# A change to a kernel

A Trainium2 kernel in raw Bass. Each change is traced through the code before it is run; then its result is given, and at the end why.

## The inputs

From the reference program:

~~~python
D_MODEL = 1024
BATCH = 1
SEQ = 256
DEPTH = 2
DEC_BATCH = 8
DEC_SEQ = 1
PAST_LEN = 2048
PAGE_SIZE = 128
MIX_WIDTH = D_MODEL
BRANCH = MIX_WIDTH // 4
S5_CH = 16
S5_GROUPS = BRANCH // S5_CH
S5_STATE = 64
HG_HEADS = 4
HG_DK = BRANCH // HG_HEADS
HG_DV = BRANCH // HG_HEADS
GLA_HEADS = 4
GLA_DK = BRANCH // (2 * GLA_HEADS)
GLA_DV = BRANCH // GLA_HEADS
GLA_LOWRANK = 16
GLA_TAU = 16.0
RET_HEADS = 4
RET_DK = BRANCH // (2 * RET_HEADS)
RET_DV = BRANCH // RET_HEADS
GATED_CHUNK = 16
RET_CHUNK = 64
ROPE_BASE = 10000.0
EPS = 1e-6
SPLIT_WIDTHS = (BRANCH, BRANCH,
                BRANCH, BRANCH, BRANCH, BRANCH,
                GLA_HEADS * GLA_DK, GLA_HEADS * GLA_DK, BRANCH, GLA_LOWRANK, BRANCH,
                RET_HEADS * RET_DK, RET_HEADS * RET_DK, BRANCH, BRANCH)
N_IN = sum(SPLIT_WIDTHS)
kernel_name = 'hybrid_s5_hgrn2_gla_retnet_step'
~~~

The reference program's inputs, by name, type and shape:

~~~text
x_prompt: float32 [1, 256, 1024]
x_sample: float32 [8, 1, 1024]
state_s5_re: float32 [2, 8, 16, 64]
state_s5_im: float32 [2, 8, 16, 64]
state_hgrn: float32 [2, 8, 4, 64, 64]
state_gla: float32 [2, 8, 4, 32, 64]
state_ret: float32 [2, 8, 4, 32, 64]
norm_w: float32 [2, 1024]
final_norm_w: float32 [1024]
w_in: float32 [2, 1024, 3088]
w_out: float32 [2, 1024, 1024]
s5_lam_re: float32 [2, 16, 64]
s5_lam_im: float32 [2, 16, 64]
s5_log_step: float32 [2, 16]
s5_b_re: float32 [2, 16, 64, 16]
s5_b_im: float32 [2, 16, 64, 16]
s5_c_re: float32 [2, 16, 16, 64]
s5_c_im: float32 [2, 16, 16, 64]
s5_d: float32 [2, 256]
s5_w_glu: float32 [2, 256, 256]
hgrn_lb_logits: float32 [2, 256]
hgrn_norm_w: float32 [2, 256]
gla_w_gate_up: float32 [2, 16, 128]
gla_b_gate: float32 [2, 128]
gla_norm_w: float32 [2, 256]
ret_norm_w: float32 [2, 256]
~~~

## The kernel

This version passes the check below. Parts that the changes do not touch are left out, as marked.

~~~python
from contextlib import ExitStack
from math import factorial
import numpy as np
import concourse.bass as bass
# ... lines 5 to 11 stand in the diff
DEPTH = 2
D = 1024
KT = D // P
TP = 256
NS = 8
TT = TP + NS
NCH = 25
NZ = 8
NP = NCH - NZ
BL = 32
NB = TP // BL
NL = 5
SL = 4
SC = TP // SL
# ... lines 26 to 35 stand in the diff
TWO_PI = 6.283185
GELU_A, GELU_C = 0.044715, 0.7978845608028654
(C_LR, C_F0, C_F1, C_Q0, C_Q1, C_GQ, C_GK, C_I0, C_I1, C_GV0, C_GV1,
 C_RQ, C_RK, C_RV0, C_RV1, C_U0, C_U1) = range(NP)
CHUNKS = [2048, 768, 896, 512, 640, 1536, 1664, 1024, 1152, 1792, 1920, 2320, 2448, 2576, 2704, 0, 128,
          256, 384, 1280, 1408, 2064, 2192, 2832, 2960]
(Q_NORM, Q_FINAL, Q_LOGIT, Q_GLAB, Q_HEADG, Q_S5D, Q_LR, Q_LI, Q_LS, Q_END) = np.cumsum(
    [0, DEPTH * KT, KT, DEPTH * 2, DEPTH, DEPTH * 6, DEPTH * S5T, DEPTH * S5T, DEPTH * S5T,
     DEPTH * S5T]).tolist()
_CW = [("m64", 2), ("m32", 4), ("m32q", 4), ("m2", 2), ("gamma", 1), ("mult", NPW + SC),
       ("reset", TT), ("ident", P), ("rot", P),
# ... lines 47 to 95 left out
    mask = np.zeros((P, NL, 64), np.int32)
    for lev in range(NL):
        h = 1 << lev
        right = np.array([x for x in range(P) if (x // h) % 2 == 1])
        mask[:, lev, :] = (p[:, None] // (2 * h) == right[None, :] // (2 * h)) & ((p[:, None] // h) % 2 == 0)
    return big, mask
def build(nc, xt, w_in, w_out, par_d, s5m, w_glu, w_up, s5_in, hg_in, gla_in, ret_in, cst, msk,
          y_out, s5p_out, hgp_out, glap_out, retp_out, s5s_out, hgs_out, glas_out, rets_out):
    with ExitStack() as ctx:
        def sb(name, *shape, dt=F32):
            return ctx.enter_context(nc.sbuf_tensor(name, [P, *shape], dt))
# ... lines 107 to 117 stand in the diff
        ones_d = sb("ones_d", P)
        qv = sb("qv", 8, TT)
        q3, qk = zs[:, 0:3, :], zs[:, 3:6, :]
        gates = sb("gates", 6, TT)
        x3, tl = gates[:, 0:3, :], gates[:, 3:6, :]
        k3 = sb("k3", 3, TT)
        eb = sb("eb", 3, TT)
        ke = sb("ke", 3, TT)
        u = sb("u", 2, TT)
        lr_t, rstd = u[:, 0, :], u[:, 1, :]
        v = sb("v", 6, TT)
# ... lines 129 to 158 left out
        LS = DEPTH * S5T
# ... lines 160 to 180 left out
        sr = sb("sr", S5T, SC + NS)
        si = sb("si", S5T, SC + NS)
        s5i = sb("s5i", DEPTH, 2, S5T, NS)
# ... lines 184 to 191 left out
        wup = sb("wup", DEPTH, P)
        glu = rqm
        pr = [ctx.enter_context(nc.psum_tensor(f"pr{i}", [P, 512], F32)) for i in range(3)]
        wk = ctx.enter_context(nc.psum_tensor("wk", [P, 5, 512], F32))
        def c(name):
            return cs[:, CW[name][0]:CW[name][1]]
        x_in = [sem(f"x_in{i}") for i in range(2)]
        par_in, small_in = sem("par_in"), sem("small_in")
        cst_in = [sem(f"cst_in{i}") for i in range(4)]
        w_in_sem = [sem(f"w_slot{i}") for i in range(RING)]
        wup_in, angles_ready = sem("wup_in"), sem("angles_ready")
        wg_in = sem("wg_in")
        s5m_in = sem("s5m_in")
        state_out = sem("state_out")
        s5s_used, s5f_ready, r2_used = (sem(n) for n in ("s5s_used", "s5f_ready", "r2_used"))
# ... lines 207 to 214 stand in the diff
            sem(n) for n in ("rot_done", "rsc_done", "y_done", "vb_done", "o_done", "rst_done", "so_done", "glu_done"))
        mean_done, var_done, out_done, gtr_done, kt_done = (
            sem(n) for n in ("mean_done", "var_done", "out_done", "gtr_done", "kt_done"))
        act_step, sq_ready, rstd_ready, chunk_evac, l_ready, k3_ready, eb_ready, lexp_ready, tr_evac = (
            sem(n) for n in ("act_step", "sq_ready", "rstd_ready", "chunk_evac", "l_ready", "k3_ready", "eb_ready", "lexp_ready", "tr_evac"))
        gtr_evac, sin_ready, y_evac, tanh_ready, glu_tanh, osq_ready, ors_ready, lb_act, lb2_act = (
            sem(n) for n in ("gtr_evac", "sin_ready", "y_evac", "tanh_ready", "glu_tanh", "osq_ready", "ors_ready", "lb_act", "lb2_act"))
        dve_step, h_ready, t_ready, ls_ready, b_ready, de_ready, ld_ready, ql_ready, att_ready, lvl_used = (
            sem(n) for n in ("dve_step", "h_ready", "t_ready", "ls_ready", "b_ready", "de_ready", "ld_ready", "ql_ready", "att_ready", "lvl_used"))
        lb_ready, ph_ready, tab_ready, tmat_ready, u_ready, s5v_used, s_ready, ke_ready, qv_ready = (
            sem(n) for n in ("lb_ready", "ph_ready", "tab_ready", "tmat_ready", "u_ready", "s5v_used", "s_ready", "ke_ready", "qv_ready"))
        s3_ready, rqm_ready, attr_ready, kvb_ready, ss_ready, tin_ready, yg_ready, qm_ready, vb_used, ym_ready = (
            sem(n) for n in ("s3_ready", "rqm_ready", "attr_ready", "kvb_ready", "ss_ready", "tin_ready", "yg_ready", "qm_ready", "vb_used", "ym_ready"))
        o_ready, mean_used, mix_ready, out_used, fin_ready, st_ready, lm_ready, zero_ready = (
            sem(n) for n in ("o_ready", "mean_used", "mix_ready", "out_used", "fin_ready", "st_ready", "lm_ready", "zero_ready"))
        pool_step, bb_ready, ca_ready, fs_ready, vd_ready, q4_ready, s5s_part, set_ready = (
            sem(n) for n in ("pool_step", "bb_ready", "ca_ready", "fs_ready", "vd_ready", "q4_ready", "s5s_part", "set_ready"))
        def chain(eng, steps):
            last = [None, {}]
            def step(ins, signal=None):
                s = signal if signal is not None else steps
                n = last[1].get(s.name, 0) + 1
                last[1][s.name] = n
                ins.then_inc(s, 1)
                last[0] = (s, n)
            def settle():
                eng.wait_ge(*last[0])
# ... lines 242 to 247 left out
        def ring_free(eng, layer, i):
# ... lines 249 to 253 left out
            if i < NCH:
                eng.wait_ge(chunk_evac, layer * NCH + i + 1)
            elif i < NCH + 2:
                eng.wait_ge(mean_used, layer * 2 + i - NCH + 1)
            elif i < NCH + 8:
                t = i - NCH - 2
                eng.wait_ge(ors_ready, layer * 8 + t + (1 if t < 4 else 2))
            else:
                eng.wait_ge(out_used, layer * KT + i - NCH - 8 + 1)
        def half_used(eng, j):
            if j < 0:
                return
            before, i = divmod(j // 2, NCH + KT)
            if j % 2 == 0:
                eng.wait_ge(half_done, j // 2 + 1)
            elif i < NCH:
                eng.wait_ge(proj_done, before * NCH + i + 1)
# ... lines 271 to 280 stand in the diff
        @block.sync
        def _(sp):
            def const(i):
                part = slice(CST_AT[i], CST_AT[i + 1])
                sp.dma_start(cs[:, part], cst[:, part]).then_inc(cst_in[i], 16)
            for i in range(2):
                half = slice(KT // 2 * i, KT // 2 * (i + 1))
                sp.dma_start(x[:, half, :], xt[:, half, :]).then_inc(x_in[i], 16)
            use = 0
# ... lines 290 to 297 stand in the diff
                for i in range(NCH):
                    chunk(w_in[layer, i])
                    if layer == 0 and i == 1:
                        sp.dma_start(wup[0:16, :, :], w_up).then_inc(wup_in, 16)
                        sp.dma_start(s5m_t[:, :, :, :], s5m[0]).then_inc(s5m_in, 16)
                    if layer == 0 and i == 3:
                        const(1)
                    if layer == 0 and i == 5:
                        sp.dma_start(s5i[:, :, :, :, :], s5_in).then_inc(small_in, 16)
                        sp.dma_start(masks[:, :, :], msk).then_inc(small_in, 16)
                    if layer == 0 and i in (7, 9):
                        const(2 if i == 7 else 3)
                    if i == 11:
                        if layer:
                            sp.wait_ge(state_out, 16 * 8 * layer)
                            sp.wait_ge(so_done, layer)
                        sp.dma_start(ss[:, 0:2, :, :], hg_in[layer]).then_inc(ss_in, 16)
                        sp.dma_start(ss[:, 2, :, :], gla_in[layer]).then_inc(ss_in, 16)
                        sp.dma_start(ss[:, 3, :, :], ret_in[layer]).then_inc(ss_in, 16)
                    if i == NCH - 3:
                        sp.wait_ge(bb_ready, layer + 1)
                        sp.wait_ge(ca_ready, layer + 1)
                        sp.dma_start(wg, w_glu[layer]).then_inc(wg_in, 16)
                for i in range(KT):
                    chunk(w_out[layer, i])
                    if i == 3 and layer + 1 < DEPTH:
                        sp.wait_ge(glu_done, layer + 1)
                        sp.dma_start(s5m_t[:, :, :, :], s5m[layer + 1]).then_inc(s5m_in, 16)
                    if i == 4:
                        sp.wait_ge(s5f_ready, layer + 1)
                        sp.wait_ge(s3_ready, layer + 1)
                        sp.wait_ge(ss_ready, layer + 1)
                        sp.wait_ge(st_ready, layer + 1)
                    if i >= 4:
# ... lines 332 to 334 left out
                                  (glas_out[layer], ss[:, 2, :, :]), (rets_out[layer], ss[:, 3, :, :]))
                        for dst, src in states[2 * (i - 4):2 * (i - 4) + 2]:
                            sp.dma_start(dst, src).then_inc(state_out, 16)
            sp.wait_ge(state_out, 16 * 8 * DEPTH)
            for k in range(0, KT, 2):
                sp.wait_ge(fin_ready, k + 2)
                sp.dma_start(y_out[:, k:k + 2, :], h[:, k:k + 2, :]).then_inc(out_sem, 16)
            sp.wait_ge(out_sem, 16 * KT // 2)
        @block.tensor
        def _(pe):
# ... lines 345 to 361 stand in the diff
                    pe.wait_ge(sum_ready, n)
                    nc.tensor.matmul(wk[:, 0, 0:TT], ones_d[:, :], h[:, 0, :], start=True, stop=False)
                    pe.wait_ge(sq_ready, n * KT + KT)
                    nc.tensor.matmul(wk[:, 0, 0:TT], ones_d[:, :], h[:, KT - 1, :], start=False, stop=True).then_inc(ms_done, 1)
                    return
                for k in range(KT):
                    pe.wait_ge(sq_ready, k + 1)
                    mm = nc.tensor.matmul(wk[:, 0, 0:TT], ones_d[:, :], h[:, k, :], start=(k == 0), stop=(k == KT - 1))
                mm.then_inc(ms_done, 1)
            def project(layer, i):
                product(layer, i, proj_done, 2 * layer if i == 0 else None)
# ... lines 373 to 378 left out
            def s5_turn(layer):
                pe.wait_ge(bb_ready, layer + 1)
                pe.wait_ge(attr_ready, layer + 1)
                for r in range(4):
                    for n in range(4):
                        src = (bb_re, bb_im)[r // 2][:, 4 * (r % 2) + n, :, :]
                        mm = nc.tensor.transpose(wk[:, r, P * n:P * n + P], src.rearrange("p j c -> p (j c)"), c("ident"))
                    mm.then_inc(gtr_done, 1)
            def s5_response(layer):
                pe.wait_ge(ca_ready, layer + 1)
                pe.wait_ge(tr_evac, layer * 6 + 6)
                for s in range(S5T):
                    for n, (b, ca) in enumerate(((bb_re, ca_re), (bb_im, ca_im))):
                        mm = nc.tensor.matmul(wk[32 * (s // 4):32 * (s // 4) + 32, 4, P * (s % 4):P * (s % 4) + P], b[:, s, 0, :],
                                              ca[:, s, 0:SL, :].rearrange("p j c -> p (j c)"),
                                              start=(n == 0), stop=(n == 1))
                mm.then_inc(kt_done, 1)
            def s5_inputs(layer):
                pe.wait_ge(u_ready, layer + 1)
                pe.wait_ge(gtr_evac, layer * 4 + 4)
                for n in range(2):
                    for s in range(S5T):
                        a = (NS + SC) * (s % 4)
                        mm = nc.tensor.matmul(wk[:, 2 * n + s // 4, a:a + NS + SC], gtr[:, n, s, :], ub[:, s, 0:NS + SC],
                                              start=True, stop=True)
                mm.then_inc(s5v_done, 1)
            def s5_outputs(layer, n):
# ... lines 406 to 411 left out
                for s in range(4 * n, 4 * n + 4):
# ... lines 413 to 416 left out
                    mm = nc.tensor.matmul(dst, ca_im[:, s, 1:NPW, :].rearrange("p j c -> p (j c)"), si[:, s, :],
                                          start=False, stop=True)
                mm.then_inc(y_done, 1)
            def diagonal(layer):
# ... lines 421 to 424 left out
                for t in range(2):
                    nc.tensor.matmul(wk[:, t, 0:TP], c("mean64"), qk[:, t, 0:TP], start=True, stop=True)
                    mm = nc.tensor.matmul(wk[:, t, TP:2 * TP], c("pair")[64 * t:64 * t + 64, :], qk[64 * t:64 * t + 64, 2, 0:TP], start=True, stop=True)
                mm.then_inc(diag_done, 1)
            def level(layer, n):
# ... lines 430 to 433 left out
                for blk in range(2):
                    S, T = slice(P * blk, P * blk + P), slice(64 * blk, 64 * blk + 64)
# ... lines 436 to 439 left out
                    mm = nc.tensor.matmul(wk[:, bank + 1, TP * blk:TP * blk + TP], dl[n % 3][:, 2, S], ql[n % 2][:, 4:8, T],
                                          start=True, stop=True)
                mm.then_inc(lvl_done, 1)
            def turn(layer, r, tiles):
# ... lines 444 to 448 left out
                for n, t in enumerate(tiles):
                    mm = nc.tensor.transpose(wk[:, 4, P * n:P * n + P], t, c("ident"))
                mm.then_inc(tr_done, 1)
            def block_states(layer):
# ... lines 453 to 456 left out
                for blk in range(2):
                    for j in range(4):
# ... lines 459 to 464 left out
                        for hd in range(4):
                            mm = nc.tensor.matmul(wk[32 * hd:32 * hd + 32, j, (3 * blk + 2) * 64:(3 * blk + 2) * 64 + 64],
# ... lines 467 to 469 left out
                mm.then_inc(kv_done, 1)
            def rotate(layer):
                pe.wait_ge(chunk_evac, layer * NCH + C_RK + 1)
                pe.wait_ge(lvl_used, layer * NL + 4)
                for n in range(2):
                    mm = nc.tensor.matmul(wk[:, 2 + n, 0:TT], c("rot"), r2[:, n, :], start=True, stop=True)
                mm.then_inc(rot_done, 1)
            def ret_scores(layer):
                pe.wait_ge(rqm_ready, layer + 1)
                pe.wait_ge(s3_ready, layer + 1)
                for hd in range(4):
                    rows = slice(64 * (hd // 2), 64 * (hd // 2) + 64)
                    nc.tensor.matmul(wk[:, hd, 0:TP], r2[rows, 1, 0:P], rqm[rows, hd % 2, 0:TP], start=True, stop=True)
                    mm = nc.tensor.matmul(wk[:, hd, TP:384], r2[rows, 1, P:TP], rqm[rows, hd % 2, P:TP], start=True, stop=True)
                mm.then_inc(rsc_done, 1)
            def sample_v(layer, n):
                pe.wait_ge(vd_ready, layer * 3 + n + 1)
                if n == 0:
                    pe.wait_ge(s5v_used, layer + 1)
                    for t in range(2):
                        mm = nc.tensor.matmul(wk[:, t, :], c("mean64"), vd[:, t, :], start=True, stop=True)
                else:
                    for t in range(2):
                        mm = nc.tensor.matmul(wk[:, 1 + n, :], c(("sel_a", "sel_b")[t]), vd[:, t, :],
                                              start=(t == 0), stop=(t == 1))
                mm.then_inc(vb_done, 1)
            def gated_outputs(layer, kind):
# ... lines 497 to 500 left out
                for t in range(2):
                    for hh in range(2):
# ... lines 503 to 509 left out
                        for b in range(1, NB):
                            st = s3[:, t if kind == 0 else 2, b, :]
                            q = qm[:, 4 * kind + 2 * t + hh, BL * b:BL * b + BL]
                            mm = nc.tensor.matmul(wk[rows, kind, TP * t + BL * b:TP * t + BL * b + BL], st, q,
                                                  start=False, stop=(t == 1 and b == NB - 1), skip_group_check=True)
                mm.then_inc(o_done, 1)
            def ret_outputs(layer):
                for t in range(2):
                    for hh in range(2):
# ... lines 519 to 521 left out
                        mm = nc.tensor.matmul(wk[rows, 2, TP * t + P:TP * t + TP], vt[:, 1, 4 + t, rows],
                                              attr[:, 2 * t + hh, TP:384], start=False, stop=(t == 1), skip_group_check=True)
                mm.then_inc(o_done, 1)
                for blk in range(2):
                    mm = nc.tensor.matmul(wk[:, 3, 0:TP], krt[:, blk, :],
                                          vt[:, blk, 4:6, :].rearrange("p a c -> p (a c)"), start=(blk == 0), stop=(blk == 1))
                mm.then_inc(rst_done, 1)
            def sample_outputs(layer, part):
# ... lines 530 to 537 left out
                else:
                    for n in range(2):
                        for b in range(NS):
                            a = 32 + 4 * (NS * n + b)
                            mm = nc.tensor.matmul(wk[0:64, 4, a:a + 4], ss[:, 2 + n, b, :], qs_gr[:, n, b, :],
                                                  start=True, stop=True)
                    mm.then_inc(so_done, 1)
            def glu_gate(layer):
# ... lines 546 to 548 left out
                for m in range(2):
                    for k in range(2):
                        mm = nc.tensor.matmul(wk[:, m, 0:TT], wg[:, k, m, :], yg[:, k, :],
                                              start=(k == 0), stop=(k == 1))
                mm.then_inc(glu_done, 1)
            def ret_means(layer):
                pe.wait_ge(o_ready, layer * 4 + 4)
                for t in range(2):
                    i = NCH + t
                    ring_free(pe, layer, i)
                    nc.tensor.matmul(ring_bank(layer, i)[:, 0:TT], c("mean64"), o[:, 4 + t, :], start=True, stop=True)\
                        .then_inc(mean_done, 1)
            def head_norms(layer):
                for t in range(6):
# ... lines 563 to 565 left out
                    nc.tensor.matmul(ring_bank(layer, i)[:, 0:TT], c("mean64"), osq[:, t, :], start=True, stop=True)\
                        .then_inc(var_done, 1)
            def project_out(layer, m):
                product(layer, NCH + 8 + m, out_done, 2 * layer + 1 if m == 0 else None)
            pe.wait_ge(zero_ready, 1)
            for layer in range(DEPTH):
                mean_square(layer)
                for i in range(NCH - 1):
# ... lines 574 to 607 left out
                    if i == NP + 4:
                        sample_v(layer, 0)
                    if i == NP + 5:
                        sample_v(layer, 1)
                    if i == NP + 6:
                        sample_v(layer, 2)
# ... lines 614 to 626 left out
            mean_square(DEPTH)
        @block.scalar
        def _(act):
            step, settle = chain(act, act_step)
            fn = nc.scalar.activation
            def use_logs():
                nc.scalar.preload_act_table_set("natural_log_exp_and_others")
            def use_silu():
                nc.scalar.preload_act_table_set("silu_and_others")
            def rsqrt_of(src, dst, signal):
                step(fn(dst, src, ACT.Ln, bias=EPS))
                settle()
                step(fn(dst, dst, ACT.Exp, scale=-0.5), signal)
            def norm(n):
                for k in range(KT):
# ... lines 642 to 689 stand in the diff
                settle()
                step(fn(lbt[:, :, 1], lbt[:, :, 1], ACT.Exp, scale=-1.0))
                settle()
                step(fn(lbt[:, :, 1], lbt[:, :, 1], ACT.Ln, bias=1.0), lb_act)
            def gate_logs(layer):
                act.wait_ge(lrup_done, layer + 1)
                if layer:
                    act.wait_ge(b_ready, layer)
                step(fn(x3[:, 2, :], wk[:, 1, 0:TT], ACT.Identity, bias=par(Q_GLAB + layer)))
                settle()
                step(fn(tl, x3, ACT.Abs))
                settle()
                step(fn(tl, tl, ACT.Exp, scale=-1.0))
                settle()
                step(fn(tl, tl, ACT.Ln, bias=1.0), l_ready)
            def keys(layer):
                act.wait_ge(t_ready, layer + 1)
                for t in range(2):
                    step(fn(k3[:, t, :], k3[:, t, :], ACT.Exp, scale=-1.0, bias=lbc[:, layer, t, 1:2]),
                         k3_ready if t == 1 else None)
                if layer:
                    act.wait_ge(ls_ready, layer + 1)
                    for t in range(2):
                        step(fn(eb[:, t, :], x3[:, t, :], ACT.Abs, bias=lbc[:, layer, t, 2:3]))
                    settle()
                    step(fn(eb[:, 0:2, :], eb[:, 0:2, :], ACT.Exp, scale=-1.0))
                    settle()
                    step(fn(eb[:, 0:2, :], eb[:, 0:2, :], ACT.Ln, bias=1.0), lb2_act)
            def decays(layer):
                act.wait_ge(b_ready, layer + 1)
                step(fn(eb[:, :, :], tl, ACT.Exp), eb_ready)
                act.wait_ge(de_ready, layer + 1)
                step(fn(ke[:, :, 0:TP], ke[:, :, 0:TP], ACT.Exp), eb_ready)
            def level_exp(layer, n):
                act.wait_ge(ld_ready, layer * NL + n + 1)
                step(fn(dl[n % 3], dl[n % 3], ACT.Exp), lexp_ready)
            def turned(layer, r, dst):
                act.wait_ge(tr_done, layer * 6 + r + 1)
                n = dst.free_size()
                step(fn(dst, wk[:, 4, 0:n] if len(dst.shape) == 2 else
                        wk[:, 4, 0:n].rearrange("p (a b) -> p a b", a=dst.shape[1]) if len(dst.shape) == 3 else
                        wk[:, 4, 0:n].rearrange("p (a b c) -> p a b c", a=dst.shape[1], b=dst.shape[2]), ACT.Copy), tr_evac)
            def s5_turned(layer, rounds):
                for r in rounds:
                    act.wait_ge(gtr_done, layer * 4 + r + 1)
# ... lines 735 to 744 stand in the diff
            act.dma_start(parm[:, :], par_d).then_inc(par_in, 16)
# ... lines 746 to 756 stand in the diff
                    lower_bounds()
                evac(layer, C_LR, lr_t[0:16, :])
                evac(layer, C_F0, x3[:, 0, :])
                evac(layer, C_F1, x3[:, 1, :])
                gate_logs(layer)
                evac_heads(layer, C_Q0, 0, qv[:, 0:2, :], "m64")
                if layer:
                    keys(layer)
                evac_heads(layer, C_Q1, 1, qv[:, 2:4, :], "m64")
                if layer == 0:
# ... lines 767 to 792 left out
                for i in range(NP, NCH):
                    if i == NCH - 1:
# ... lines 795 to 797 left out
                        step(fn(yt2, yt2, ACT.Tanh, scale=GELU_C), tanh_ready)
                    silu(layer, i)
                    if i == NP + 1:
                        act.wait_ge(angles_ready, layer + 1)
                        sines(sinc, cosc)
                        s5_turned(layer, range(4))
                act.wait_ge(glu_done, layer + 1)
                step(fn(glu[:, :, :], wk[:, 0:2, 0:TT], ACT.Tanh, scale=0.5), glu_tanh)
                use_logs()
                for tiles in (range(0, 4), range(4, 6)):
                    for t in tiles:
                        act.wait_ge(var_done, layer * 6 + t + 1)
                        step(fn(rs[:, t, :], ring_bank(layer, NCH + 2 + t)[:, 0:TT], ACT.Ln, bias=EPS), ors_ready)
# ... lines 811 to 817 stand in the diff
            step, settle = chain(dve, dve_step)
            tt, ts, stt, cp = (nc.vector.tensor_tensor, nc.vector.tensor_scalar,
                               nc.vector.scalar_tensor_tensor, nc.vector.tensor_copy)
            def scale_x(n, weights, signal):
                dve.wait_ge(rstd_ready, n + 1)
# ... lines 823 to 834 stand in the diff
                dve.wait_ge(lb_act, 1)
                step(ts(lbt[:, :, 2], lbt[:, :, 0], 0.0, None, ALU.min))
                step(ts(lbt[:, :, 3], lbt[:, :, 0], 0.0, None, ALU.max))
                settle()
                step(tt(lbc[:, 1, :, 0], lbt[:, :, 2], lbt[:, :, 1], ALU.subtract))
                step(stt(out=lbc[:, 1, :, 1], in0=lbt[:, :, 3], scalar=-1.0, in1=lbt[:, :, 1], op0=ALU.mult, op1=ALU.subtract))
                settle()
                step(tt(lbc[:, 1, :, 2], lbc[:, 1, :, 1], lbc[:, 1, :, 0], ALU.subtract))
                settle()
            def accurate_exp(dst, src, tmp):
# ... lines 845 to 849 left out
                step(ts(k, k, MAGIC, None, ALU.subtract))
# ... lines 851 to 864 left out
            def s5_phases():
# ... lines 866 to 877 left out
                step(ts(sw[:, 3, :], sw[:, 2, :], MAGIC, MAGIC, ALU.add, ALU.subtract))
                settle()
                step(tt(sw[:, 2, :], sw[:, 2, :], sw[:, 3, :], ALU.subtract))
# ... lines 881 to 883 left out
                step(ts(sw[:, 4, :], sw[:, 3, :], MAGIC, MAGIC, ALU.add, ALU.subtract))
                settle()
                step(tt(turn4[:, :], sw[:, 3, :], sw[:, 4, :], ALU.subtract))
# ... lines 887 to 903 left out
            def s5_turns(turn, mult, dst_sin, dst_cos, signal):
# ... lines 905 to 908 left out
                step(ts(r, t, MAGIC, MAGIC, ALU.add, ALU.subtract))
                settle()
                step(tt(dst_sin[:, :, :], t, r, ALU.subtract))
                step(ts(t, t, 0.25, None, ALU.add))
                settle()
                step(ts(r, t, MAGIC, MAGIC, ALU.add, ALU.subtract))
                settle()
                step(tt(dst_cos[:, :, :], t, r, ALU.subtract), signal)
# ... lines 917 to 920 left out
            def s5_coefficients():
# ... lines 922 to 937 left out
                step(tt(sw[:, 8, :], sw[:, 8, :], sw[:, 9, :], ALU.subtract))
# ... lines 939 to 949 left out
                step(tt(gre[:, :, :], gre[:, :, :], gt1[:, :, :], ALU.subtract))
                step(tt(gim[:, :, :], gim[:, :, :], gt2[:, :, :], ALU.add), tab_ready)
            def s5_c(layer, part):
                L = slice(S5T * layer, S5T * layer + S5T)
                dve.wait_ge(s5m_in, 16 * (layer + 1))
                if layer:
                    dve.wait_ge(y_done, layer * 2)
# ... lines 957 to 960 left out
                if part == 0:
# ... lines 962 to 964 left out
                    step(tt(ca_re[:, :, :, :], ca_re[:, :, :, :], t, ALU.subtract))
                else:
# ... lines 967 to 969 left out
                    step(stt(out=ca_im[:, :, :, :], in0=ca_im[:, :, :, :], scalar=-1.0, in1=t, op0=ALU.mult, op1=ALU.subtract),
                         ca_ready)
            def s5_b(layer):
# ... lines 973 to 982 left out
                step(tt(bb_re, bb_re, bb_t, ALU.subtract))
# ... lines 984 to 987 left out
            def s5_within(layer):
                settle()
                if layer:
                    dve.wait_ge(y_done, layer * 2)
# ... lines 992 to 1003 left out
            def s5_relay(layer):
                dve.wait_ge(chunk_evac, layer * NCH + C_U1 + 1)
                if layer:
                    dve.wait_ge(y_done, layer * 2)
                for a in range(4):
# ... lines 1009 to 1012 left out
                    for n, dst in enumerate((qrt(ub, 3)[:, :, NS + SC:], qrt(ub, 0)[:, :, 0:NS])):
                        step(cp(dst.rearrange("p (t s) k -> p t s k", t=2)[:, :, a, :], qrt(u, a)[:, :, TP:TT]),
                             u_ready if a == 3 and n == 1 else None)
            def s5_scan(layer):
# ... lines 1017 to 1031 left out
                for n in range(2):
                    step(tt(s5n[:, n, :, :].rearrange("p (a s) b -> p a s b", a=2),
                            s5t[:, 2 * n, :, :].rearrange("p (a s) b -> p a s b", a=2),
                            inputs[n][:, :, :, 0:NS], ALU.add), s5v_used if n else None)
                settle()
                step(tt(t[0], t[0], t[1], ALU.add))
                step(tt(t[2], t[2], t[3], ALU.subtract))
# ... lines 1039 to 1046 left out
                step(tt(sr[:, :, 1:SC], t[0][:, :, 0:SC - 1], t[2][:, :, 0:SC - 1], ALU.subtract))
                step(tt(s5f[:, 0, :], t[0][:, :, SC - 1], t[2][:, :, SC - 1], ALU.subtract))
# ... lines 1049 to 1055 left out
            def gate(layer):
# ... lines 1057 to 1059 left out
                step(stt(out=x3, in0=x3, scalar=0.0, in1=tl, op0=ALU.min, op1=ALU.subtract), ls_ready)
# ... lines 1061 to 1074 left out
                step(tt(ke[:, :, 0:TP].rearrange("p a (b t) -> p a b t", t=BL),
                        bb[:, :, :, BL - 1:BL].to_broadcast([P, 3, NB, BL]), bb, ALU.subtract), de_ready)
            def halves(ap, n):
                return ap.rearrange("p g (n w h) -> p g n w h", w=2, h=1 << n)
            def level_diff(layer, n):
                if n >= 3:
                    dve.wait_ge(lvl_done, layer * NL + n - 2)
                b = halves(tl[:, :, 0:TP], n)
                d = halves(dl[n % 3], n)
                hh = 1 << n
                mid = b[:, :, :, 0, hh - 1:hh].to_broadcast([P, 3, TP // (2 * hh), hh])
                step(tt(d[:, :, :, 1, :], b[:, :, :, 1, :], mid, ALU.subtract))
                step(tt(d[:, :, :, 0, :], mid, b[:, :, :, 0, :], ALU.subtract), ld_ready)
            def level_operands(layer, n):
# ... lines 1089 to 1091 left out
                d, kk = halves(dl[n % 3], n), halves(k3[:, :, 0:TP], n)
                qq = halves(qv[:, :, 0:TP], n)
                dst = ql[n % 2].rearrange("p g (n h) -> p g n h", h=1 << n)
                step(tt(d[:, :, :, 0, :], kk[:, :, :, 0, :], d[:, :, :, 0, :], ALU.mult))
                for t, G in enumerate((slice(0, 2), slice(2, 4), slice(4, 8))):
# ... lines 1097 to 1099 left out
            def level_scores(layer, n):
                dve.wait_ge(lvl_done, layer * NL + n + 1)
                settle()
                for g in range(2):
                    out = halves(att[:, g], n)[:, :, :, 1, :]
# ... lines 1105 to 1107 left out
            def decayed_q(layer):
                if layer:
                    dve.wait_ge(ors_ready, layer * 8)
                for t, G in enumerate((slice(0, 2), slice(2, 4), slice(4, 8))):
# ... lines 1112 to 1205 left out
            def s5_mix(layer):
# ... lines 1207 to 1209 left out
                for t in range(2):
                    step(stt(out=zs[:, t, :], in0=glu[:, t, :], scalar=0.5, in1=zs[:, t, :], op0=ALU.mult, op1=ALU.mult), mix_ready)
            def center(layer):
                for t in range(2):
                    dve.wait_ge(mean_done, layer * 2 + t + 1)
                    step(tt(o[:, 4 + t, :], o[:, 4 + t, :], ring_bank(layer, NCH + t)[:, 0:TT], ALU.subtract), mean_used)
            def square_outputs(layer, part):
                settle()
                step(tt(osq[:, part, :], o[:, part, :], o[:, part, :], ALU.mult), osq_ready)
            def head_gates(layer, tiles):
                dve.wait_ge(chunk_evac, layer * NCH + NP + 2 + tiles.stop)
                settle()
                for t in tiles:
                    step(stt(out=zs[:, 2 + t, :], in0=o[:, t, :], scalar=par(Q_HEADG + layer * 6 + t), in1=zs[:, 2 + t, :],
                             op0=ALU.mult, op1=ALU.mult))
            def head_mix(layer):
                for t in range(6):
                    if t in (0, 4):
# ... lines 1228 to 1234 stand in the diff
            def sum_squares(layer, m):
                dve.wait_ge(sq_ready, (layer + 1) * KT + m + 1)
                settle()
                step(tt(h[:, 0, :], h[:, 0, :], h[:, m, :], ALU.add), sum_ready if m == KT - 2 else None)
            step(nc.vector.memset(ones_d[:, :], 1.0 / D), zero_ready)
            step(nc.vector.memset(sr[:, :, 0:1], 0.0))
            step(nc.vector.memset(si[:, :, 0:1], 0.0))
            settle()
            dve.wait_ge(par_in, 16)
            dve.wait_ge(cst_in[0], 16)
            s5_phases()
            for layer in range(DEPTH):
                scale_x(layer, Q_NORM + layer * KT, h_ready)
# ... lines 1248 to 1305 left out
                        sum_squares(layer, m - 1)
            scale_x(DEPTH, Q_FINAL, fin_ready)
        @block.gpsimd
        def _(pool):
            step, settle = chain(pool, pool_step)
            tt, cp = nc.gpsimd.tensor_tensor, nc.gpsimd.tensor_copy
            def s5_samples(layer):
                L = slice(S5T * layer, S5T * layer + S5T)
                a_r = are[:, L, 1:2].to_broadcast([P, S5T, NS])
                a_i = aim[:, L, 1:2].to_broadcast([P, S5T, NS])
# ... lines 1316 to 1321 stand in the diff
                step(tt(s5t[:, 3, :, :], s_i, a_r, ALU.mult))
                step(cp(sr[:, :, SC:], s_r))
                step(cp(si[:, :, SC:], s_i))
# ... lines 1325 to 1341 stand in the diff
                    pool.wait_ge(cst_in[3], 16)
                if n == 0:
                    pool.wait_ge(lvl_done, layer * NL + NL)
                    pool.wait_ge(bb_ready, layer + 1)
                else:
                    pool.wait_ge(vb_done, layer * 3 + n)
                for t in range(2):
                    step(tt(vd[:, t, :].rearrange("p (b c) -> p b c", b=NS),
                            v[:, 2 * n + t, TP:TT].unsqueeze(2).to_broadcast([P, NS, 64]),
                            c("eye64").unsqueeze(1).to_broadcast([P, NS, 64]), ALU.mult), vd_ready if t else None)
# ... lines 1352 to 1358 left out
                step(nc.gpsimd.tensor_scalar(k4[:, 3, :], r2[:, 1, TP:TT], 32 ** -0.5, None, ALU.mult))
                for t in range(2):
                    step(cp(qs_hg[:, t, :, :], qv[:, 2 * t:2 * t + 2, TP:TT].rearrange("p h b -> p b h")))
                step(cp(qs_gr[:, 0, :, :], qv[:, 4:8, TP:TT].rearrange("p h b -> p b h")))
                step(tt(qs_gr[:, 1, :, :], r2[:, 0, TP:TT].unsqueeze(2).to_broadcast([P, NS, 4]),
                        c("m32").unsqueeze(1).to_broadcast([P, NS, 4]), ALU.mult), q4_ready)
                settle()
            def decay_sample_state(layer, n):
                step(tt(ss[:, n, :, :], ss[:, n, :, :], f4[:, n, :].unsqueeze(2).to_broadcast([P, NS, 64]), ALU.mult),
                     fs_ready if n == 3 else None)
# ... lines 1369 to 1398 stand in the diff
def layouts(d):
    f = {k: np.ascontiguousarray(a) for k, a in d.items()}
    L = DEPTH
    out = {}
    xa = np.concatenate([f["x_prompt"][0], f["x_sample"][:, 0]], 0)
    out["xt"] = xa.reshape(TT, KT, P).transpose(2, 1, 0)
    w = f["w_in"]
    wi = np.zeros((L, NCH, P, KT, P), np.float32)
    for i, col in enumerate(CHUNKS):
        n = 16 if i == C_LR else P
# ... lines 1409 to 1411 left out
    def tiles(a, n):
# ... lines 1413 to 1418 left out
    step = np.repeat(f["s5_log_step"][:, :, None], 64, 2)
    out["par"] = np.concatenate([
        tiles(f["norm_w"], KT), tiles(f["final_norm_w"], KT), tiles(f["hgrn_lb_logits"], 2), tiles(f["gla_b_gate"], 1),
        tiles(heads, 6), tiles(skip, 8), s5(f["s5_lam_re"]), s5(f["s5_lam_im"]), s5(step)], 1)
    m = np.zeros((L, P, 4, S5T, 32), np.float32)
    for i, name in enumerate(("s5_b_re", "s5_b_im", "s5_c_re", "s5_c_im")):
# ... lines 1425 to 1438 left out
def kernel(**inputs):
# ... lines 1440 to 1448 left out
    L = DEPTH
# ... lines 1450 to 1460 left out
~~~

## The check

Each version is built for the chip and then run in the instruction-level simulator with its race detector on. The run must end, and the outputs must be finite and agree with the reference within bounds. A version can fail by a data race, a semaphore race, a deadlock, NaN or inf, wrong values, a read of memory that it has not written, or a refusal by the build. The simulator fills memory that was never written with NaN and refuses most reads of bytes that still belong to an earlier tile. The race detector takes semaphore waits and drains, with what follows from them, as order. Queue order serves between TensorE's matmuls and transposes, except in the row-tile case below; on another engine it does not order a compute instruction's write after an earlier compute instruction's read, whatever the distance. It also counts as data races, when nothing orders them, two engines on one PSUM bank and 32-partition quadrant, reads included; two matmuls from different row tiles of one tiling mode into one bank and quadrant; and two Pool instructions in which different Q7 cores both read or both write the same 16 partitions, the cores being counted from each operand's start partition. A wait on an engine's compute instruction covers its earlier compute instructions. Most reads of SBUF or PSUM bytes last written under another tensor's name are refused, padding included.

## Change 1, to the kernel above

~~~diff
--- before.py
+++ after.py
@@ -5,7 +5,6 @@
 from concourse import mybir
 F32 = mybir.dt.float32
 I32 = mybir.dt.int32
-F32R = mybir.dt.float32r
 ALU = mybir.AluOpType
 ACT = mybir.ActivationFunctionType
 P = 128
@@ -26,10 +25,7 @@
 S5T = 8
 NPW = SL + 1
 KH = KT // 2
-RING = 7
-WSLOTS = 4
-A_LO_POOL = (0, 1, 2, 4)
-A_LO_DVE = (3, 5, 6, 7)
+RING = 16
 EPS = 1e-6
 LN2_HI, LN2_LO = 0.693359375, -2.12194440e-4
 MAGIC = 12582912.0
@@ -107,11 +103,9 @@
         def sem(name):
             return ctx.enter_context(nc.semaphore(name))
         x = sb("x", KT, TT)
-        a_hi, a_lo = sb("a_hi", KT, TT, dt=F32R), sb("a_lo", KT, TT, dt=F32R)
-        w_hi, w_lo = sb("w_hi", WSLOTS, KH, P, dt=F32R), sb("w_lo", WSLOTS, KH, P, dt=F32R)
         wring = sb("wring", RING, KH, P)
         zs = sb("zs", KT, TT)
-        h = zs
+        h = sb("h", KT, TT)
         parm = sb("parm", Q_END)
         cs = sb("cs", CN)
         masks = sb("masks", NL, 64, dt=I32)
@@ -207,8 +201,7 @@
         ss_in = sem("ss_in")
         out_sem = sem("out_sem")
         sum_ready, diag_used = sem("sum_ready"), sem("diag_used")
-        whi_ready, wlo_ready, half_done = (sem(n) for n in ("whi_ready", "wlo_ready", "half_done"))
-        ahi_ready, alo_pool, alo_dve = sem("ahi_ready"), sem("alo_pool"), sem("alo_dve")
+        half_done = sem("half_done")
         ms_done, proj_done, lrup_done, s5v_done, diag_done, lvl_done, tr_done, kv_done = (
             sem(n) for n in ("ms_done", "proj_done", "lrup_done", "s5v_done", "diag_done", "lvl_done", "tr_done", "kv_done"))
         rot_done, rsc_done, y_done, vb_done, o_done, rst_done, so_done, glu_done = (
@@ -271,10 +264,7 @@
             else:
                 eng.wait_ge(out_done, before * KT + i - NCH + 1)
         def part_ready(eng, n, k):
-            if k in A_LO_DVE:
-                eng.wait_ge(alo_dve, n * len(A_LO_DVE) + A_LO_DVE.index(k) + 1)
-            else:
-                eng.wait_ge(alo_pool, n * len(A_LO_POOL) + A_LO_POOL.index(k) + 1)
+            eng.wait_ge(mix_ready if n % 2 else h_ready, n // 2 * KT + k + 1)
         def ring_bank(layer, i):
             return pr[(layer * USES + i) % 3]
         block = ctx.enter_context(nc.Block())
@@ -290,8 +280,7 @@
             def chunk(src):
                 nonlocal use
                 for half in (slice(0, KH), slice(KH, KT)):
-                    if use >= RING:
-                        sp.wait_ge(wlo_ready, use - RING + 1)
+                    half_used(sp, use - RING)
                     sp.dma_start(wring[:, use % RING, :, :], src[:, half]).then_inc(w_in_sem[use % RING], 16)
                     use += 1
             for layer in range(DEPTH):
@@ -345,17 +334,17 @@
             use = [0]
             def product(layer, i, done, operand):
                 ring_free(pe, layer, i)
+                act_in = h if done is proj_done else zs
                 for half in range(2):
-                    slot = use[0] % WSLOTS
+                    slot = use[0] % RING
+                    pe.wait_ge(w_in_sem[slot], 16 * (use[0] // RING + 1))
                     use[0] += 1
-                    pe.wait_ge(wlo_ready, use[0])
                     for n in range(KH):
                         k = KH * half + n
                         if operand is not None:
                             part_ready(pe, operand, k)
-                        for p, (w, a) in enumerate(((w_hi, a_hi), (w_hi, a_lo), (w_lo, a_hi))):
-                            mm = nc.tensor.matmul(ring_bank(layer, i)[:, 0:TT], w[:, slot, n, :], a[:, k, :],
-                                                  start=(k == 0 and p == 0), stop=(k == KT - 1 and p == 2))
+                        mm = nc.tensor.matmul(ring_bank(layer, i)[:, 0:TT], wring[:, slot, n, :], act_in[:, k, :],
+                                              start=(k == 0), stop=(k == KT - 1))
                     mm.then_inc(done if half else half_done, 1)
             def mean_square(n):
                 if n:
@@ -642,48 +631,24 @@
                     if n == 0 and k % (KT // 2) == 0:
                         act.wait_ge(x_in[2 * k // KT], 16)
                     if n:
-                        if k < KT - 1:
-                            split_weights((n - 1) * (NCH + KT) + NCH + k + 2)
                         act.wait_ge(out_used, (n - 1) * KT + k + 1)
                     step(fn(h[:, k, :], x[:, k, :], ACT.Square), sq_ready)
                 act.wait_ge(ms_done, n + 1)
                 if n:
                     act.wait_ge(h_ready, n * KT)
                 rsqrt_of(wk[:, 0, 0:TT], rstd, rstd_ready)
-            def split_weights(chunk, halves=range(2)):
-                if chunk >= DEPTH * (NCH + KT):
-                    return
-                for j in (2 * chunk + n for n in halves):
-                    act.wait_ge(w_in_sem[j % RING], 16 * (j // RING + 1))
-                    half_used(act, j - WSLOTS)
-                    step(fn(w_hi[:, j % WSLOTS, :, :], wring[:, j % RING, :, :], ACT.Copy), whi_ready)
-            def split_operand(n, tiles=range(KT)):
-                for k in tiles:
-                    if n % 2 == 0:
-                        act.wait_ge(h_ready, n // 2 * KT + k + 1)
-                        if n and k == 0:
-                            act.wait_ge(out_done, n // 2 * KT)
-                    else:
-                        act.wait_ge(mix_ready, n // 2 * KT + k + 1)
-                        if k == 0:
-                            act.wait_ge(proj_done, (n // 2 + 1) * NCH)
-                    step(fn(a_hi[:, k, :], zs[:, k, :], ACT.Copy), ahi_ready)
             def evac(layer, i, dst):
-                split_weights(layer * (NCH + KT) + i + 2, [0])
                 act.wait_ge(proj_done, layer * NCH + i + 1)
                 m = dst.shape[0]
                 step(fn(dst, ring_bank(layer, i)[0:m, 0:TT], ACT.Copy), chunk_evac)
-                split_weights(layer * (NCH + KT) + i + 2, [1])
             def sines(s, c):
                 step(fn(s[:, :, :], s[:, :, :], ACT.Sin, scale=TWO_PI))
                 step(fn(c[:, :, :], c[:, :, :], ACT.Sin, scale=TWO_PI), sin_ready)
             def evac_heads(layer, i, t, heads, masks):
-                split_weights(layer * (NCH + KT) + i + 2, [0])
                 act.wait_ge(proj_done, layer * NCH + i + 1)
                 for n in range(heads.shape[1]):
                     step(fn(heads[:, n, :], ring_bank(layer, i)[:, 0:TT], ACT.Copy, scale=c(masks)[:, n:n + 1]))
                 step(fn(q3[:, t, :], ring_bank(layer, i)[:, 0:TT], ACT.Copy, scale=64.0 if t < 2 else 32 ** -0.5), chunk_evac)
-                split_weights(layer * (NCH + KT) + i + 2, [1])
             def lower_bounds():
                 act.wait_ge(lb_ready, 1)
                 step(fn(lbt[:, :, 1], lbt[:, :, 0], ACT.Abs))
@@ -735,10 +700,8 @@
                     step(fn(gtr[:, r // 2, 4 * (r % 2):4 * (r % 2) + 4, :].rearrange("p s m -> p (s m)"),
                             wk[:, r, :], ACT.Copy), gtr_evac)
             def silu(layer, i):
-                split_weights(layer * (NCH + KT) + i + 2, [0])
                 act.wait_ge(proj_done, layer * NCH + i + 1)
                 step(fn(zs[:, i - NP, :], ring_bank(layer, i)[:, 0:TT], ACT.Silu), chunk_evac)
-                split_weights(layer * (NCH + KT) + i + 2, [1])
             def s5_evac(layer, n):
                 act.wait_ge(y_done, layer * 2 + n + 1)
                 step(fn(yb[:, NY // 2 * n:NY // 2 * n + NY // 2], wk[:, 4, 0:NY // 2], ACT.Copy), y_evac)
@@ -746,11 +709,7 @@
             act.dma_start(cs[:, 0:CST_AT[1]], cst[:, 0:CST_AT[1]]).then_inc(cst_in[0], 16)
             use_logs()
             for layer in range(DEPTH):
-                if layer == 0:
-                    split_weights(0)
                 norm(layer)
-                split_operand(2 * layer)
-                split_weights(layer * (NCH + KT) + 1)
                 if layer == 0:
                     act.wait_ge(par_in, 16)
                     act.wait_ge(cst_in[0], 16)
@@ -811,7 +770,6 @@
                     settle()
                     part = rs[:, tiles.start:tiles.stop, :]
                     step(fn(part, part, ACT.Exp, scale=-0.5), ors_ready)
-                    split_operand(2 * layer + 1, range(0, 2) if tiles.start == 0 else range(2, KT))
             norm(DEPTH)
         @block.vector
         def _(dve):
@@ -823,12 +781,6 @@
                 for k in range(KT):
                     step(stt(out=h[:, k, :], in0=x[:, k, :], scalar=par(weights + k), in1=rstd,
                              op0=ALU.mult, op1=ALU.mult), signal)
-                if n < DEPTH:
-                    lower_parts(2 * n)
-            def lower_parts(n):
-                for k in A_LO_DVE:
-                    dve.wait_ge(ahi_ready, n * KT + k + 1)
-                    step(tt(a_lo[:, k, :], zs[:, k, :], a_hi[:, k, :].bitcast(F32), ALU.subtract), alo_dve)
             def lower_bounds():
                 step(tt(lbt[:, :, 0], par(Q_LOGIT + 2, 2), par(Q_LOGIT, 2), ALU.subtract), lb_ready)
                 step(nc.vector.memset(lbc[:, 0, :, :], 0.0))
@@ -1228,7 +1180,6 @@
                         dve.wait_ge(ors_ready, layer * 8 + (5 if t == 0 else 8))
                         settle()
                     step(tt(zs[:, 2 + t, :], zs[:, 2 + t, :], rs[:, t, :], ALU.mult), mix_ready)
-                lower_parts(2 * layer + 1)
             def residual(layer, m):
                 dve.wait_ge(out_done, layer * KT + m + 1)
                 step(tt(x[:, m, :], x[:, m, :], ring_bank(layer, NCH + 8 + m)[:, 0:TT], ALU.add), out_used)
@@ -1316,6 +1267,9 @@
                 s_r, s_i = s5i[:, layer, 0, :, :], s5i[:, layer, 1, :, :]
                 if layer == 0:
                     pool.wait_ge(small_in, 32)
+                else:
+                    pool.wait_ge(s5v_used, layer)
+                    pool.wait_ge(y_done, layer * 2)
                 step(tt(s5t[:, 0, :, :], s_r, a_r, ALU.mult))
                 step(tt(s5t[:, 1, :, :], s_i, a_i, ALU.mult))
                 step(tt(s5t[:, 2, :, :], s_r, a_i, ALU.mult))
@@ -1325,17 +1279,6 @@
                 settle()
                 step(tt(s5t[:, 0, :, :], s5t[:, 0, :, :], s5t[:, 1, :, :], ALU.subtract))
                 step(tt(s5t[:, 2, :, :], s5t[:, 2, :, :], s5t[:, 3, :, :], ALU.add), s5s_part)
-            def split_weights(last):
-                for j in range(split[0], 2 * min(last + 1, DEPTH * (NCH + KT))):
-                    split[0] = j + 1
-                    pool.wait_ge(whi_ready, j + 1)
-                    half_used(pool, j - WSLOTS)
-                    step(tt(w_lo[:, j % WSLOTS, :, :], wring[:, j % RING, :, :],
-                            w_hi[:, j % WSLOTS, :, :].bitcast(F32), ALU.subtract), wlo_ready)
-            def lower_parts(n):
-                for k in A_LO_POOL:
-                    pool.wait_ge(ahi_ready, n * KT + k + 1)
-                    step(tt(a_lo[:, k, :], zs[:, k, :], a_hi[:, k, :].bitcast(F32), ALU.subtract), alo_pool)
             def sample_v(layer, n):
                 pool.wait_ge(chunk_evac, layer * NCH + (C_I1, C_GV1, C_RV1)[n] + 1)
                 if n == 0 and layer == 0:
@@ -1369,30 +1312,17 @@
             step(nc.gpsimd.memset(att[:, :, :], 0.0))
             step(nc.gpsimd.memset(ub[:, :, :], 0.0))
             step(nc.gpsimd.memset(tmat[:, :, :], 0.0), set_ready)
-            split = [0]
             for layer in range(DEPTH):
-                at = layer * (NCH + KT)
-                if layer == 0:
-                    split_weights(0)
-                lower_parts(2 * layer)
-                split_weights(at + 12)
                 if layer == 0:
                     for n in range(2):
                         pool.wait_ge(cst_in[n], 16)
+                    pool.wait_ge(tab_ready, 1)
                 s5_samples(layer)
-                split_weights(at + 15)
                 sample_gates(layer)
                 for n in range(4):
-                    split_weights(at + 16 + n)
                     decay_sample_state(layer, n)
-                sample_v(layer, 0)
-                split_weights(at + 23)
-                sample_v(layer, 1)
-                split_weights(at + 24)
-                sample_v(layer, 2)
-                split_weights(at + 26)
-                lower_parts(2 * layer + 1)
-                split_weights(at + NCH + KT)
+                for n in range(3):
+                    sample_v(layer, n)
 _OUTS = [("y", (P, KT, TT)), ("s5p", (DEPTH, P, 2, S5T)), ("hgp", (DEPTH, P, 2, 64)), ("glap", (DEPTH, P, 64)),
          ("retp", (DEPTH, P, 64)), ("s5s", (DEPTH, P, 2, S5T, NS)), ("hgs", (DEPTH, P, 2, NS, 64)),
          ("glas", (DEPTH, P, NS, 64)), ("rets", (DEPTH, P, NS, 64))]
~~~

### Trace

Step 1. Hunks in diff order.
- The `F32R` name goes.
- `RING` becomes 16; `WSLOTS`, `A_LO_POOL` and `A_LO_DVE` go.
- `a_hi`, `a_lo`, `w_hi` and `w_lo` go; `h` stops being `zs` and gets its own tensor.
- Semaphores `whi_ready`, `wlo_ready`, `ahi_ready`, `alo_pool`, `alo_dve` go; `half_done` stays; `w_slot` grows from 7 to 16.
- `part_ready` waits on `mix_ready` or `h_ready`.
- `chunk` on SP waits through `half_used(sp, use - RING)`.
- `product` multiplies `wring` by `h` or `zs`, one matmul per k, after a wait on `w_in_sem`.
- ACT loses `split_weights` and `split_operand`; DVE and Pool lose `lower_parts`, and Pool its `split_weights`.
- Pool `s5_samples` gains `s5v_used` and `y_done` waits for layer 1; the layer 0 loop gains `tab_ready`.

Step 2. Space, per partition. `a_hi` and `a_lo` free 2·8·264·4 = 16896 bytes; `w_hi` and `w_lo` free 2·4·4·128·4 = 16384. `wring` grows by 9·2048 = 18432, and `h` adds 8448. The net is −6400 bytes. Semaphores rise by 9 − 5 = 4, and the visible declarations come to about 120 against the 256 on the core, of which some are reserved. Neither can refuse the build.

Step 3. Is each new operand legal? `nc.tensor.matmul(ring_bank(layer, i)[:, 0:TT], wring[:, slot, n, :], act_in[:, k, :], ...)` has a [128,128] F32 stationary, a [128,264] F32 moving operand and 264 F32 outputs. That is 1056 bytes, inside one 2 KiB bank, as the Trainium skill's PSUM page requires. `start=(k == 0)` opens the group and `stop=(k == KT - 1)` closes it over two halves, and nothing else writes that ring bank meanwhile. Plain F32 replaces a three-product split, so precision is not reduced.

Step 4. Does the ring reload a slot too early? Uses 0 to 15 call `half_used` with a negative j and return. Use 16 (chunk 8, half 0) passes j = 0: `half_done` ≥ 1, the end of chunk 0's first half, which is the reader of slot 0. Use 17 passes j = 1: `proj_done` ≥ 1. Use 66 (layer 1, chunk 0) passes j = 50, chunk 25: `before` = 0, i = 25, j even, so `half_done` ≥ 26. j = 51 waits `out_done` ≥ 1. For the last use, 131, j = 115: chunk 57, `before` = 1, i = 24, `proj_done` ≥ 50. `mm.then_inc(done if half else half_done, 1)` gives one increment per half, so every count matches.

Step 5. Does PE see landed weights? Use 0 waits 16 on slot 0, use 16 waits 32, use 131 (slot 3) waits 16·9 = 144. Slot 3 takes uses 3, 19, ..., 131, which is nine DMAs. Only one DMA per slot is in flight, because its successor waits for the matmuls that came after PE's wait. The DMA page's warning about sharing a semaphore between transfers is therefore met.

Step 6. Can SP now deadlock? Its issue order is unchanged and its ring waits are looser: eight chunks of lead instead of three and a half. At i = 22 it waits `bb_ready` and `ca_ready` with chunks 0 to 22 issued, as before. At the output chunk i = 3 it waits `glu_done`, with all projections issued. The blocking points did not move.

Step 7. Does a farther-ahead SP overwrite something? In layer 1, `ss` is reloaded after `state_out` 128 and `so_done`. `s5m_t` follows `glu_done`. `wg` follows `bb_ready` and `ca_ready`, and the earlier `glu_done` wait in SP's own order covers layer 0's readers. None of these relied on the ring count.

Step 8. Is `h` safe as a separate tensor? Squares for n = 1 overwrite it after `act.wait_ge(out_used, (n - 1) * KT + k + 1)`. `out_used` follows `out_done`, and that PE instruction follows all 25 projections that read `h`. `scale_x` then waits `rstd_ready`, which follows `ms_done`, so the mean-square matmuls have read. `sum_squares` adds on DVE and PE waits `sum_ready`. After the last `scale_x`, `y_out` reads `h` behind `fin_ready`. Writers under the name `h` are ACT then DVE, before each read.

Step 9. Is `zs` complete when the output product reads it? `part_ready(pe, 2 * layer + 1, k)` waits `mix_ready` ≥ 8·layer + k + 1. `s5_mix` signals for tiles 0 and 1, `head_mix` for 2 to 7, which is the mapping that the removed `split_operand` used. For the layer's first projection, n = 2·layer gives `h_ready` ≥ 8·layer + k + 1, and `scale_x` gives eight per layer. In layer 1 the next `zs` writes (`q3`, `qk`, then `silu`) follow layer 1's `proj_done`, which lies behind layer 0's output matmuls on PE.

Step 10. What went with the ACT and DVE blocks? ACT no longer waits `h_ready` before `evac`, yet `proj_done` implies all eight through PE. Before the second norm writes `rstd`, ACT still waits `h_ready`. DVE's lost `ahi_ready` waits ordered only `a_lo`; `residual` still waits `out_done`.

Step 11. PE used to learn of Pool's progress through `wlo_ready`. Could layer 1 overwrite `qv`, `v` or `r2` while Pool still reads layer 0? `sample_v` on PE waits `vd_ready` up to 3 for layer 0. That is Pool's last layer 0 instruction, so everything before it is covered, and layer 1's projections follow on PE.

Step 12. Pool now runs earlier. In layer 0 it needs `are` and `aim`; `pool.wait_ge(tab_ready, 1)` follows the last printed step of `s5_coefficients`. In layer 1, `s5t` is rewritten after `s5v_used` ≥ 1, the increment on the DVE step that reads `s5t[:, 2, ...]`, the `s5t[:, 0, ...]` read being earlier. `sr[:, :, SC:]` and `si` are rewritten after `y_done` ≥ 2, so both output halves are read. Neither wait needs Pool's layer 1 work, so no cycle forms.

Step 13. `sample_gates` opens in left-out lines, so its own waits are not shown, nor is the declaration of `s5t`. Previously `split_weights(at + 15)` also held Pool back there. The printed lines show no missing wait. `sample_v` has its own `chunk_evac`, `lvl_done`, `bb_ready` and `vb_done` waits.

Step 14. No fault is found. The riskiest new access is Pool's early rewrite of `s5t`, `sr` and `si` in layer 1, closed by `pool.wait_ge(s5v_used, layer)` and `pool.wait_ge(y_done, layer * 2)`. What remains is a data race in Pool's unseen gate lines. The forecast is that the version passes.

Verdict before the run: it passes the check (chance of passing: 77 in 100).

### Result

The version passed the check. It also gave the right result on a Trainium2 chip.

## Why change 1 passed

A near version failed with a data race:

~~~text
RaceCondition: Single-core race (core 0)
READ(sr) without proper synchronization with prior op WRITE(sr) which is Pool instruction #39, but this READ is only synchronized with Pool instructions through #34.
Prior Instruction I-3283 :  PL TensorCopy out=[dt.float32@sr_set+64:[[576, 128], [72, 8], [1, 8]]] in=[dt.float32@s5i_set+128:[[256, 128], [1, 64]]]  update:S[pool_step]++1
Current Instruction I-873 :  PE Matmult out=[dt.float32@wk_set+2048:[[2560, 128], [1, 72]]] in=[dt.float32@sr_set:[[576, 128], [1, 72]], dt.float32@ca_re_set+32:[[1280, 128], [1, 128]]] start_tensor_calc=False stop_tensor_calc=False tile_size=(128, 128) tile_position=(0, 0) 
~~~

From that version to this one:

~~~diff
--- before.py
+++ after.py
@@ -1268,4 +1268,7 @@
                 if layer == 0:
                     pool.wait_ge(small_in, 32)
+                else:
+                    pool.wait_ge(s5v_used, layer)
+                    pool.wait_ge(y_done, layer * 2)
                 step(tt(s5t[:, 0, :, :], s_r, a_r, ALU.mult))
                 step(tt(s5t[:, 1, :, :], s_i, a_i, ALU.mult))
~~~

The weak place is Pool's layer 1 `s5_samples`, which rewrites `s5t`, `sr` and `si`. In the earlier kernel Pool reached it only after `lower_parts(2 * layer)` had waited `ahi_ready`. That count follows layer 1's norm, hence layer 0's output products, hence layer 0's `s5_outputs` on TensorE. The change deletes `lower_parts` and Pool's `split_weights`, so that order must come from elsewhere.

`pool.wait_ge(y_done, layer * 2)` supplies it: `y_done` 2 stands on the last matmul of the second half that reads `sr` and `si`. `pool.wait_ge(s5v_used, layer)` names DVE's reads of `s5t`. By the printed lines those were already ordered: Pool's layer 0 `sample_v` with n = 1 waits `vb_done` 1, and TensorE waits `s5v_used` 1 before the matmuls that raise it.

The near version lacks just these two waits. Its message names Pool's write #39 to `sr` from `s5i_set+128`, which is layer 1 (128 elements per layer), and a TensorE read, I-873, ordered only through Pool #34. Four `tt` steps precede the `sr` copy, so #34 is Pool's last layer 0 instruction. The read is layer 0's: the added waits only place Pool's write after layer 0 work, which would not have ordered a layer 1 read after the write, and with them the version passes.

The deciding rule is from the check: the race detector takes semaphore waits and drains, with what follows from them, as order, and without `y_done` nothing of that kind orders Pool's write after TensorE's read. The `s5t` half of the pair was not shown by that message (not run alone).

The trace in hindsight. Step 12 decided it: it names the rewritten buffers, `s5v_used` ≥ 1 and `y_done` ≥ 2, and the near version's message confirms the `y_done` line. Step 11's claim that `vd_ready` 3 is Pool's last layer 0 instruction agrees with #34.

Step 10 is false in "ordered only `a_lo`": `ahi_ready` followed ACT's waits, among them `act.wait_ge(proj_done, (n // 2 + 1) * NCH)`, so DVE also inherited that order. The pass shows that no needed order was lost.

Step 13 rested on left-out lines of `sample_gates`; the result settles that doubt. The recounted sums hold: −6400 bytes, four more semaphores, `half_done` 26, `proj_done` 50, and 144 on slot 3.

To carry over. When a change deletes work whose waits also held an engine back between layers, list each buffer that this engine rewrites in the next layer and find a remaining wait on that buffer's last reader on every other engine.
